# A change to a kernel

A Trainium2 kernel in raw Bass. Each change is traced through the code before it is run; then its result is given, and at the end why.

## The inputs

From the reference program:

~~~python
D_MODEL = 1024
BATCH = 1
SEQ = 512
DEPTH = 1
DEC_BATCH = 8
DEC_SEQ = 8
PAST_LEN = 4096
PAGE_SIZE = 128
D_MIX = D_MODEL
D_POOL = D_MIX // 2
D_CONV = D_MIX - D_POOL
POOL_WINDOWS = (2, 4, 8, 16)
N_POOL_GROUPS = len(POOL_WINDOWS)
POOL_GROUP = D_POOL // N_POOL_GROUPS
POOL_STATE = max(POOL_WINDOWS) - 1
CONV_HEADS = 8
CONV_HEAD_DIM = D_CONV // CONV_HEADS
CONV_W = 3
D_IN = D_POOL + 3 * D_CONV
N_EXPERT_GROUPS = 4
EXPERTS_PER_GROUP = 8
N_EXPERTS = N_EXPERT_GROUPS * EXPERTS_PER_GROUP
TOP_K_IN_GROUP = 2
D_EXPERT = D_MODEL // 2
DEEPNORM_ALPHA = (2.0 * DEPTH) ** 0.25
DEEPNORM_BETA = (8.0 * DEPTH) ** -0.25
LN_EPS = 1e-5
kernel_name = "hymba_pool_shortconv_hiermoe_step"
_drawn_inputs = setup_inputs
def setup_inputs(seed: int = 0) -> dict:
    key = jax.random.key(seed)
    ks = jax.random.split(key, 20)
    f32 = jnp.float32
    nrm = lambda k, shape, s: jax.random.normal(k, shape, f32) * s
    return {
        "x_prompt": nrm(ks[0], (BATCH, SEQ, D_MODEL), 1.0),
        "x_sample": nrm(ks[1], (DEC_BATCH, DEC_SEQ, D_MODEL), 1.0),
        "state_pool": nrm(ks[2], (DEC_BATCH, POOL_STATE, D_POOL), 1.0),
        "state_conv": nrm(ks[3], (DEC_BATCH, CONV_W - 1, D_CONV), 1.0),
        "w_in": nrm(ks[4], (D_MODEL, D_IN), D_MODEL ** -0.5),
        "w_pool_map": nrm(ks[5], (N_POOL_GROUPS, POOL_GROUP, POOL_GROUP), POOL_GROUP ** -0.5),
        "pool_scale": 1.0 + nrm(ks[6], (D_POOL,), 0.02),
        "conv_w": nrm(ks[7], (CONV_W, D_CONV), CONV_W ** -0.5),
        "w_out": nrm(ks[8], (D_MIX, D_MODEL), D_MIX ** -0.5 * DEEPNORM_BETA),
        "ln1_g": 1.0 + nrm(ks[9], (D_MODEL,), 0.02),
        "ln1_b": nrm(ks[10], (D_MODEL,), 0.02),
        "w_group": nrm(ks[11], (D_MODEL, N_EXPERT_GROUPS), D_MODEL ** -0.5),
        "b_group": nrm(ks[12], (N_EXPERT_GROUPS,), 0.01),
        "w_expert": nrm(ks[13], (D_MODEL, N_EXPERTS), D_MODEL ** -0.5),
        "b_expert": nrm(ks[14], (N_EXPERTS,), 0.01),
        "w1": nrm(ks[15], (N_EXPERTS, D_MODEL, D_EXPERT), D_MODEL ** -0.5),
        "w3": nrm(ks[16], (N_EXPERTS, D_MODEL, D_EXPERT), D_MODEL ** -0.5),
        "w2": nrm(ks[17], (N_EXPERTS, D_EXPERT, D_MODEL), D_EXPERT ** -0.5 * DEEPNORM_BETA),
        "ln2_g": 1.0 + nrm(ks[18], (D_MODEL,), 0.02),
        "ln2_b": nrm(ks[19], (D_MODEL,), 0.02),
    }
def setup_inputs(seed=0):
    import zlib
    import numpy as np
    out = dict(_drawn_inputs(seed))
    spreads = {}
    factors = {'pool_scale': 11.355, 'b_group': 8.0, 'b_expert': 22.51, 'ln2_g': 8.368, 'ln2_b': 8.213}
    for name, (base, spread) in spreads.items():
        noise = np.random.default_rng([zlib.crc32(name.encode()), seed]).standard_normal(out[name].shape)
        drawn = base * np.exp(spread * noise) if base else spread * noise
        out[name] = __import__('jax').numpy.asarray(drawn.astype(out[name].dtype))
    for name, factor in factors.items():
        out[name] = (out[name] * factor).astype(out[name].dtype)
    return out
~~~

## The kernel

This version passes the check below. Parts that the changes do not touch are left out, as marked.

~~~python
from contextlib import ExitStack
import concourse.bass as bass
from concourse import mybir
F32 = mybir.dt.float32
F32R = mybir.dt.float32r
BF16 = mybir.dt.bfloat16
I32 = mybir.dt.int32
ALU = mybir.AluOpType
ACT = mybir.ActivationFunctionType
AX = mybir.AxisListType
P = 128
D = 1024
KD = D // P
SEQ = 512
NB, NS = 8, 8
T = SEQ + NB * NS
HALF = T // 2
NT = 5
ROWS = [P, P, P, P, NB * NS]
# ... lines 20 to 28 left out
EG, EPG = 4, 8
E = EG * EPG
NR = EG + E
F = 512
KF = F // P
SLOTS = 64
XTILES = (2 * T) // SLOTS
TILES = E + 1 + XTILES
NQ = (T - 1) // SLOTS
ALPHA = 2.0 ** 0.25
# ... lines 39 to 45 stand in the diff
FH = F // 2
DH = D // 2
KH = KD // 2
B1, B3, BY, BHT = 0, 1, 2, 5
BX, BXT = (3, 6), (4, 7)
BASE = 16512
X_AT = BASE
BLOCKS_AT = X_AT + 4 * NT * D
# ... lines 54 to 60 stand in the diff
    loads = [(kind, t) for t in range(2) for kind in ("w1", "w3", "w2")]
    for m in range(1, PAIRS):
        tiles = [t for t in (2 * m, 2 * m + 1) if t != SHARED + 1]
        loads += [(kind, t) for t in tiles for kind in ("w1", "w3")] + [("w2", t) for t in tiles]
# ... lines 65 to 73 stand in the diff
    ctx = ExitStack()
# ... lines 75 to 80 stand in the diff
        sample_rows = y_sample.rearrange("b s (g d) -> (b s g) d", g=2)
# ... lines 82 to 88 stand in the diff
        for part in ("high", "low"):
            xT.append(at(f"xT_{part}", here, KD, T, dt=F32R))
            here += 4 * KD * T
# ... lines 92 to 96 left out
        wout_part = [[at("w_out_high0", BLOCKS_AT + 4 * 6 * BLK, KD, DP, dt=F32R),
                      at("w_out_low0", BLOCKS_AT + 4 * 7 * BLK, KD, DP, dt=F32R)],
                     [at("w_out_high1", BLOCKS_AT, KD, DP, dt=F32R),
                      at("w_out_low1", BLOCKS_AT + 4 * 8 * BLK, KD, DP, dt=F32R)]]
# ... lines 101 to 115 stand in the diff
            for size in shape[1:]:
# ... lines 117 to 123 stand in the diff
        ye_mem = sb("ye", [P, 2, DH])
        ident = sb("ident", [P, P])
        before_at = small[0]
        before = sb("before", [P, P], BF16)
        order = nc.alloc_sbuf_tensor_at("order", [1, E], I32, offset=before_at)
        ones = sb("ones", [P, P], BF16)
        iota = sb("iota", [P, SLOTS])
# ... lines 131 to 139 left out
        rstd = sb("rstd", [P, NT, 2])
# ... lines 141 to 143 left out
        rel = sb("rel", [P, 2 * NT])
        first_row = sb("first_row", [P, TILES], I32)
# ... lines 146 to 158 stand in the diff
        b_router = ye_flat[:, DP + KD * NR:DP + KD * NR + NR]
        win_a = blocks[:, 7, :].rearrange("p (k c) -> p k c", k=KD)
# ... lines 161 to 176 left out
        pool_rows = ln1[:, 0, 0:DP]
        conv_rows = ln1[:, 0, DP:2 * DP]
# ... lines 179 to 184 stand in the diff
            def take(*shape):
                n = 1
# ... lines 187 to 211 left out
        pos, quot, base, expert, tile_no, col, later, near, last_one = [take(NT * 2) for _ in range(9)]
# ... lines 213 to 217 left out
        over = io_flat[:, 2688:2688 + XTILES * E].rearrange("p (a e) -> p a e", a=XTILES)
        over_n = take(XTILES)
        ps = ctx.enter_context(nc.psum_tensor("ps", [P, 8, 512], F32))
# ... lines 221 to 240 left out
        mix_is_high, mix_is_low = sem("mix_is_high"), sem("mix_is_low")
        wout_is_high, wout_is_low = sem("wout_is_high"), sem("wout_is_low")
# ... lines 243 to 249 stand in the diff
        logits_done, logits_kept = sem("logits_done"), sem("logits_kept")
        diff_ready, exp_ready = sem("diff_ready"), sem("exp_ready")
        mask_ready = sem("mask_ready")
        pos_done, count_done = sem("pos_done"), sem("count_done")
# ... lines 254 to 263 stand in the diff
        h_done, silu_ready, h_ready = sem("h_done"), sem("silu_ready"), sem("h_ready")
        h_turned, hT_ready = sem("h_turned"), sem("hT_ready")
        y_done, y_kept = sem("y_done"), sem("y_kept")
        y_filled = sem("y_filled")
        first_cleared, first_stored = sem("first_cleared"), sem("first_stored")
        prev_cleared = sem("prev_cleared")
        prev_loaded = [sem(f"prev_loaded{w}") for w in range(ZR)]
        prev_added = sem("prev_added")
        final_ready = sem("final_ready")
# ... lines 273 to 278 stand in the diff
        step = sem("step")
        block = ctx.enter_context(nc.Block())
        def wait(eng, semaphore, value):
            if not (isinstance(value, int) and value == 0):
                eng.wait_ge(semaphore, value)
# ... lines 284 to 289 left out
        def _(sp):
            win = w_in.rearrange("(p k) c -> p k c", k=KD)
            wout = w_out.rearrange("(j p) d -> p j d", p=P)
            def load_x(j):
                sp.dma_start(x_tok[0:ROWS[j], j, :], token_rows(x_prompt, x_sample, j)).then_inc(x_loaded[j], 16)
# ... lines 295 to 316 left out
            def load_in(b, w, e):
                src = w[e] if isinstance(e, int) else w[bass.DynSlice(e, 1)].rearrange("e d f -> (e d) f")
                if isinstance(e, int) and e < 2:
                    sp.dma_start(in_block(b).rearrange("p (g c) f -> p g c f", g=2),
                                 src.rearrange("(g p c) f -> p g c f", g=2, c=KH)).then_inc(block_loaded[b], 16)
                else:
                    sp.dma_start(in_block(b), src.rearrange("(p c) f -> p c f", c=KD)).then_inc(block_loaded[b], 16)
            def load_out(b, e):
                src = w2[e] if isinstance(e, int) else w2[bass.DynSlice(e, 1)].rearrange("e f d -> (e f) d")
                sp.dma_start(out_block(b).rearrange("p (g c) d -> p g c d", g=2),
                             src.rearrange("(g p c) d -> p g c d", g=2, c=KF // 2)).then_inc(block_loaded[b], 16)
            for j in range(NT):
                sp.dma_start(first_dram[j * P:j * P + ROWS[j], :], token_rows(x_prompt, x_sample, j)).then_inc(first_cleared, 16)
# ... lines 330 to 336 left out
            sp.dma_start(win_b, wout[:, :, 512:D]).then_inc(wout_loaded[1], 16)
# ... lines 338 to 344 left out
            sp.wait_ge(out_done, NT)
            load_in(6, w1, 2)
            load_in(7, w3, 2)
            sp.wait_ge(out_done, 2 * NT)
# ... lines 349 to 360 stand in the diff
                p = t if t <= SHARED else t - 1
                if p < EARLY:
                    return p
                if t not in chosen:
                    chosen[t] = sp.value_load(order[0:1, p:p + 1], min_val=0, max_val=E - 1)
                return chosen[t]
# ... lines 367 to 378 stand in the diff
                load(n)
            sp.wait_ge(extra_ready, 1)
            n_more = sp.value_load(extra[0:1, XTILES:XTILES + 1], min_val=1, max_val=XTILES + 1)
            with sp.If(n_more > 1):
# ... lines 383 to 391 stand in the diff
            pe.wait_ge(consts_made, 1)
            def turn_x(j):
                r = ROWS[j]
                pe.wait_ge(x_loaded[j], 16)
                for h in range(2):
# ... lines 397 to 399 left out
                    for i in range(4):
                        mm = pe.transpose(ps[:, b, i * r:(i + 1) * r], x_view[0:r, j, 4 * h + i, :], ident[0:r, 0:r])
                    mm.then_inc(x_turned, 1)
            for j in range(4):
                turn_x(j)
            def turn_rows():
                pe.wait_ge(rows_loaded, 80)
                for g in range(NG):
                    mm = pe.transpose(ps[:, 6, g * 120:(g + 1) * 120], pool_rows[0:120, g * P:(g + 1) * P],
                                      ident[0:120, 0:120])
                mm.then_inc(rows_turned, 1)
                for g in range(NG):
                    pe.transpose(ps[:, 7, g * 4:(g + 1) * 4], chan_rows[0:4, g * P:(g + 1) * P], ident[0:4, 0:4])
                    mm = pe.transpose(ps[:, 7, 16 + g * 16:32 + g * 16], conv_rows[0:16, g * P:(g + 1) * P],
                                      ident[0:16, 0:16])
                mm.then_inc(rows_turned, 1)
            def project(c):
# ... lines 417 to 422 left out
                for h in range(2):
# ... lines 424 to 427 left out
                    for i, (a, b) in enumerate(((0, 0), (0, 1), (1, 0))):
                        for k in range(KD):
                            mm = pe.matmul(ps[:, 2 * (c % 2) + h, 0:HALF], w_part[a][:, c % 2, k, :],
# ... lines 431 to 527 left out
            for i in range(NT):
                for j in range(i + 1):
                    mm = pe.matmul(ps[:, 5, i * E:(i + 1) * E], before[:, :] if j == i else ones[:, :], mask[:, j, :],
                                   start=(j == 0), stop=(j == i))
            mm.then_inc(pos_done, 1)
            for j in range(NT):
                mm = pe.matmul(ps[:, 6, 0:E], ones[:, :], mask[:, j, :], start=(j == 0), stop=(j == NT - 1))
            mm.then_inc(count_done, 1)
            def fetch_first(i, before_last=None):
                pe.wait_ge(hot_ready, i + 1)
                if i:
                    pe.wait_ge(xe_kept, i)
                    pe.wait_ge(y_filled, i)
                for j in range(NT):
                    if before_last and j == NT - 1:
                        before_last()
                    for g in range(2):
                        mm = pe.matmul(ps[64 * g:64 * g + 64, BX[0], :], hot_first[:, i, j, :],
                                       x_tok[:, j, g * DH:(g + 1) * DH], start=(j == 0), stop=(j == NT - 1))
                mm.then_inc(fetched, 1)
            def turn_first(i):
                pe.wait_ge(xe_kept, i + 1)
                v = xe[:, 0, :].rearrange("p (q c) -> p c q", c=KH)
# ... lines 551 to 570 stand in the diff
                    mm.then_inc(xe_turned, 1)
            def into_hidden(kind, b, loads, seq, i):
                done, bank = (h1_done, B1) if kind == "w1" else (h_done, B3)
                w = in_block(b)
                wait(pe, silu_ready if kind == "w1" else h_ready, seq)
                pe.wait_ge(block_loaded[b], loads)
                for k in range(KD):
                    x = xeT[:, k, i * SLOTS:(i + 1) * SLOTS]
                    for g in range(2):
                        mm = pe.matmul(ps[64 * g:64 * g + 64, bank, 0:FH], x, w[:, k, g * FH:(g + 1) * FH],
                                       start=(k == 0), stop=(k == KD - 1))
                mm.then_inc(done, 1)
            def turn_hidden(seq):
                pe.wait_ge(h_ready, seq + 1)
                wait(pe, hT_ready, seq)
                v = h_rows.rearrange("p (q c) -> p c q", c=2)
                for c in range(2):
                    mm = pe.transpose(ps[:, BHT, c * P:(c + 1) * P], v[:, c, :], ident[:, :])
                mm.then_inc(h_turned, 1)
            def down(b, loads, seq, halfway=None):
                w = out_block(b)
                pe.wait_ge(block_loaded[b], loads)
                wait(pe, y_kept, seq)
                pe.wait_ge(hT_ready, seq + 1)
                for k in range(KF):
                    if halfway and k == KF // 2:
                        halfway()
                    for g in range(2):
                        mm = pe.matmul(ps[64 * g:64 * g + 64, BY, :], hT[:, k % 2, k // 2 * SLOTS:(k // 2 + 1) * SLOTS],
                                       w[:, k, g * DH:(g + 1) * DH], start=(k == 0), stop=(k == KF - 1))
                mm.then_inc(y_done, 1)
            def first_pair():
                fetch_first(0)
                turn_first(0)
                pe.wait_ge(xeT_ready, 1)
# ... lines 606 to 608 left out
                fetch_first(1, lambda: turn_hidden(0))
                down(2, 16, 0, lambda: turn_first(1))
# ... lines 611 to 620 stand in the diff
                into_hidden("w1", *place("w1", a), a, 0)
                into_hidden("w3", *place("w3", a), a, 0)
                into_hidden("w1", *place("w1", b), b, 1)
                turn_hidden(a)
# ... lines 625 to 632 stand in the diff
                turn_hidden(E)
# ... lines 634 to 643 stand in the diff
                    for g in range(2):
                        mm = pe.matmul(ps[64 * g:64 * g + 64, 7, 0:3 * TILES], hot_col[:, a, :],
                                       slot_val[:, a, :, :].rearrange("p b c -> p (b c)"), start=(a == 0),
                                       stop=(a == 2 * NT - 1))
                mm.then_inc(table_done, 1)
# ... lines 649 to 652 left out
            pe.wait_ge(xeT_ready, 2 * PAIRS + 2)
            last_tile()
            pe.wait_ge(extra_ready, 1)
# ... lines 656 to 665 stand in the diff
            def copy(out, in_, **kw):
                return nc.scalar.activation(out, in_, ACT.Copy, **kw)
# ... lines 668 to 673 left out
            def high_of_w(c):
# ... lines 675 to 681 left out
                copy(w_part[0][:, c % 2, :, :], (win_a, win_b)[part % 2][:, :, g * P:(g + 1) * P]).then_inc(w_high, 1)
# ... lines 683 to 758 left out
            copy(equal_flat[0:NB * CHIST, 0:DP], ps[0:NB * CHIST, 5, :]).then_inc(tail_kept, 1)
# ... lines 760 to 778 left out
            for j in range(NT):
# ... lines 780 to 785 stand in the diff
            act.wait_ge(diff_ready, 2)
            nc.scalar.activation(top[:, 3, :], top[:, 2, :], ACT.Exp).then_inc(exp_ready, 1)
            def silu_of(seq):
                wait(act, h_ready, seq)
                act.wait_ge(h1_done, seq + 1)
                nc.scalar.activation(silu, ps[:, B1, 0:FH], ACT.Silu).then_inc(silu_ready, 1)
            def keep_xe_first(i):
                act.wait_ge(fetched, i + 1)
                copy(xe[:, 0, :], ps[:, BX[0], :]).then_inc(xe_kept, 1)
            def keep_xeT_first(i):
                act.wait_ge(xe_turned, i + 1)
                for h in range(2):
# ... lines 798 to 807 stand in the diff
                    copy(xeT[:, g * KH:(g + 1) * KH, :],
                         ps[:, BXT[g], :].rearrange("p (c s) -> p c s", c=KH)).then_inc(xeT_ready, 1)
            def fill_first():
# ... lines 811 to 860 stand in the diff
                pair(m)
# ... lines 862 to 864 left out
            act.wait_ge(extra_ready, 1)
# ... lines 866 to 876 stand in the diff
        def _(pool):
            g = nc.gpsimd
            g.memset(ident[:, :], 0.0).then_inc(fills_made, 1)
            g.memset(before[:, :], 1.0).then_inc(fills_made, 1)
# ... lines 881 to 914 left out
            def rows_at(idx):
                return bass.IndirectOffsetOnAxis(ap=idx, axis=0)
            def store_first(u, idx):
                return g.indirect_dma_start(out=first_rows[:, :], out_offset=rows_at(idx), in_=ye[u], in_offset=None,
                                            bounds_check=last_row, oob_is_err=False)
            def load_prev(w, idx):
                return g.indirect_dma_start(out=prev[w], out_offset=None, in_=first_rows[:, :], in_offset=rows_at(idx),
                                            bounds_check=last_row, oob_is_err=False)
            def send_prompt(w, idx):
                return g.indirect_dma_start(out=prompt_rows[:, :], out_offset=rows_at(idx), in_=prev[w], in_offset=None,
                                            bounds_check=last_prompt_row, oob_is_err=False)
# ... lines 926 to 931 stand in the diff
            def load(t):
                w = (t - 1) % ZR
                pool.wait_ge(first_stored, 16 * t)
                wait(pool, final_stored[w], 32 * ((t - 1) // ZR))
# ... lines 936 to 940 left out
                send_sample(w, sample_row[:, t:t + 1]).then_inc(final_stored[w], 16)
# ... lines 942 to 960 stand in the diff
            n_more = pool.value_load(extra[0:1, XTILES:XTILES + 1], min_val=1, max_val=XTILES + 1)
            for w in range(ZR):
                pool.wait_ge(final_stored[w], 32 * (E // ZR))
            with pool.If(n_more > 1):
                store(E)
                with pool.Fori(1, n_more) as v:
# ... lines 967 to 973 stand in the diff
                    pool.wait_ge(y_kept, v + (E + 1))
                    pool.sem_inc(issued, 1)
                    store_first(1, row_idx[0][:, 0:1]).then_inc(first_stored, 16)
                    pool.wait_ge(final_ready, v + E)
                    pool.sem_inc(issued, 1)
                    send_prompt(0, row_idx[0][:, 1:2]).then_inc(more_stored, 16)
                    send_sample(0, row_idx[1][:, 0:1]).then_inc(more_stored, 16)
# ... lines 981 to 983 left out
        def _(dve):
# ... lines 985 to 987 left out
            def settled(ins):
                steps[0] += 1
                ins.then_inc(step, 1)
                dve.wait_ge(step, steps[0])
            v.memset(x_tok[ROWS[NT - 1]:P, NT - 1, :], 0.0).then_inc(tile_padded, 1)
            def low_of_x(i):
# ... lines 994 to 997 left out
                v.tensor_tensor(low, ps[:, turn_banks[i], 0:4 * r].rearrange("p (k t) -> p k t", k=4), high,
                                ALU.subtract).then_inc(xT_low, 1)
# ... lines 1000 to 1152 left out
            for k in range(2):
                last = v.tensor_tensor(picked[:, :, k, :].rearrange("p n (g e) -> p n g e", g=EG),
# ... lines 1155 to 1161 left out
            A = 2 * NT
# ... lines 1163 to 1174 left out
            def match_slots(n):
                wait(dve, hot_ready, n)
                wait(dve, rel_moved, n)
                v.tensor_tensor(equal[:, :, :], iota[:, :].unsqueeze(1).to_broadcast([P, A, SLOTS]),
                                rel[:, :].unsqueeze(2).to_broadcast([P, A, SLOTS]), ALU.is_equal).then_inc(matched, 1)
            both = equal[:, :, :].rearrange("p (n k) c -> p n k c", k=2)
            def sum_choices(n, into):
                dve.wait_ge(matched, n + 1)
                v.tensor_tensor(into, both[:, :, 0, :], both[:, :, 1, :], ALU.add).then_inc(hot_ready, 1)
# ... lines 1184 to 1196 stand in the diff
            match_slots(1)
            sum_choices(1, hot_first[:, 1, :, :])
# ... lines 1199 to 1229 left out
            settled(v.scalar_tensor_tensor(last_one, base, float(E - SHARED - 1), last_one, ALU.add, ALU.mult))
            settled(v.scalar_tensor_tensor(base, base, float(E), last_one, ALU.add, ALU.subtract))
# ... lines 1232 to 1239 stand in the diff
            hot4 = hot_tile.rearrange("p (n k) c -> p n k c", k=2)
            val5 = slot_val.rearrange("p (n k) b c -> p n k b c", k=2)
            seq_no = tile_no.rearrange("p (n k) -> p n k", k=2)
            after = later.rearrange("p (n k) -> p n k", k=2)
            for k in range(2):
                last = v.tensor_tensor(after[:, :, k], seq_no[:, :, k], seq_no[:, :, 1 - k], ALU.is_gt)
            settled(last)
            for k in range(2):
                last = v.tensor_tensor(after[:, :, k], after[:, :, k], tokval[:, :], ALU.mult)
            settled(last)
            for k in range(2):
# ... lines 1251 to 1254 left out
                last = v.tensor_tensor(val5[:, :, k, 1, :], hot4[:, :, k, :],
                                       gates[:, :, k].unsqueeze(2).to_broadcast([P, NT, TILES]), ALU.mult)
            last.then_inc(table_rhs_ready, 1)
            dve.wait_ge(table_done, 1)
            token, again = ps[:, 7, 0:TILES], ps[:, 7, 2 * TILES:3 * TILES]
            none, line, far = [past_cnt.rearrange("p e q -> p (e q)")[:, i * TILES:(i + 1) * TILES] for i in range(3)]
            settled(v.tensor_copy(slot_gate[:, :], ps[:, 7, TILES:2 * TILES]))
            def products(seq):
                dve.wait_ge(silu_ready, seq + 1)
                dve.wait_ge(h_done, seq + 1)
                v.scalar_tensor_tensor(h_rows, silu, slot_gate[:, bass.DynSlice(seq, 1)], ps[:, B3, 0:FH],
                                       ALU.mult, ALU.mult).then_inc(h_ready, 1)
# ... lines 1267 to 1275 stand in the diff
                v.tensor_tensor(ye[u], ye[u], ps[:, BY, :], ALU.add).then_inc(y_kept, 1)
            own, other, both_of, gap = mv[:, :], rstd[:, 0, :], rstd[:, 1, :], rstd[:, 2, :]
            def finish(t, u, w, in_order):
                dve.wait_ge(y_kept, t + 1)
                in_order(v.tensor_tensor(prev[w], prev[w], ye[u], ALU.add))
                dve.sem_inc(prev_added, 1)
# ... lines 1282 to 1290 left out
                dve.sem_inc(var_ready, 1)
# ... lines 1292 to 1294 left out
                v.scalar_tensor_tensor(prev[w], prev[w], gap[:, 0:1], ln2[:, 1, :], ALU.mult, ALU.add).then_inc(final_ready, 1)
            def final(t):
                w = (t - 1) % ZR
                dve.wait_ge(prev_loaded[w], 16 * ((t - 1) // ZR + 1))
                if t == 1:
                    dve.wait_ge(ln2_loaded, 64)
                finish(t, t % YR, w, settled)
            products(0)
            v.tensor_scalar(slot_first[:, :], again, 0.0, None, ALU.is_equal)
# ... lines 1304 to 1309 stand in the diff
            settled(v.scalar_tensor_tensor(first_row[:, :], none, FAR, line, ALU.mult, ALU.add))
            settled(v.tensor_scalar(none, far, float(2 * SEQ), FAR, ALU.is_lt, ALU.mult))
# ... lines 1312 to 1318 left out
            v.tensor_scalar(extra[0:1, 0:XTILES], over_n[0:1], float(E - 1), None, ALU.min)
            settled(v.tensor_scalar(near[0:1, 0:1], upto[0:1, E - 1:E], found[0:1], 1.0, ALU.subtract, ALU.add))
# ... lines 1321 to 1333 stand in the diff
                keep_hT(2 * m)
                final(2 * m - 1)
# ... lines 1336 to 1345 stand in the diff
            keep_hT(E)
            final(E - 1)
            add_y(E % YR, E)
            final(E)
# ... lines 1350 to 1363 stand in the diff
                    dve.wait_ge(more_loaded, i * 16)
                    count = [0]
                    def in_order(ins):
                        count[0] += 1
                        ins.then_inc(more_step, 1)
                        dve.wait_ge(more_step, i * 8 + (count[0] - 8))
                        dve.sem_inc(more_seen, 1)
# ... lines 1371 to 1374 left out
def kernel(**inputs):
# ... lines 1376 to 1380 left out
    for name in _INS:
        a = np.ascontiguousarray(inputs[name])
        arrays[f"in_{name}"] = a
        args.append(nc.dram_tensor(f"in_{name}", a.shape, mybir.dt.from_np(a.dtype), kind="ExternalInput").ap())
    for i, shape in enumerate(_OUTS):
        args.append(nc.dram_tensor(f"out_{i}", shape, F32, kind="ExternalOutput").ap())
# ... lines 1387 to 1389 left out
~~~

## The check

Each version is built for the chip and then run in the instruction-level simulator with its race detector on. The run must end, and the outputs must be finite and agree with the reference within bounds. A version can fail by a data race, a semaphore race, a deadlock, NaN or inf, wrong values, a read of memory that it has not written, or a refusal by the build. The simulator fills memory that was never written with NaN and refuses most reads of bytes that still belong to an earlier tile. The race detector takes semaphore waits and drains, with what follows from them, as order. Queue order serves between TensorE's matmuls and transposes, except in the row-tile case below; on another engine it does not order a compute instruction's write after an earlier compute instruction's read, whatever the distance. It also counts as data races, when nothing orders them, two engines on one PSUM bank and 32-partition quadrant, reads included; two matmuls from different row tiles of one tiling mode into one bank and quadrant; and two Pool instructions in which different Q7 cores both read or both write the same 16 partitions, the cores being counted from each operand's start partition. A wait on an engine's compute instruction covers its earlier compute instructions. Most reads of SBUF or PSUM bytes last written under another tensor's name are refused, padding included.

## Change 1, to the kernel above

~~~diff
--- before.py
+++ after.py
@@ -39,7 +39,7 @@
 EPS = 1e-5
 PAIR = 2 * SLOTS
 PAIRS = E // 2
-RING = 8
+EARLY_BLOCKS = 9
 YR, ZR = 4, 4
 FAR = 8192.0
 BLK = KD * F
@@ -54,7 +54,6 @@
 MIX_AT = BLOCKS_AT + 4 * 9 * BLK
 HOT_AT = MIX_AT + 4 * NT * D
 SMALL_AT = HOT_AT + 4 * D
-END_AT = BLOCKS_AT + 4 * 8 * BLK
 EARLY = 4
 SHARED = 8
 def order_of_loads():
@@ -65,9 +64,20 @@
     return loads + [(kind, E) for kind in ("w1", "w3", "w2")]
 LOADS = order_of_loads()
 PLACE = {load: n for n, load in enumerate(LOADS)}
+def homes():
+    block, before = [], []
+    for n in range(len(LOADS)):
+        old = None if n < EARLY_BLOCKS or n == 11 else n - EARLY_BLOCKS if n < 11 else n - EARLY_BLOCKS - 1
+        before.append(old)
+        block.append(n if n < EARLY_BLOCKS else EARLY_BLOCKS if old is None else block[old])
+    return block, before
+HOME, BEFORE = homes()
+LANDED = [16 * HOME[:n + 1].count(b) for n, b in enumerate(HOME)]
 def place(kind, t):
     n = PLACE[kind, SHARED if t == SHARED + 1 else t]
-    return n % RING, 16 * (n // RING + 1)
+    return HOME[n], LANDED[n]
+MORE = [HOME[n] for n in (-3, -2, -1)]
+MORE_LANDED = [16 * HOME.count(b) for b in MORE]
 def build(nc, x_prompt, x_sample, state_pool, state_conv, w_in, w_pool_map, pool_scale, conv_w, w_out,
           ln1_g, ln1_b, w_group, b_group, w_expert, b_expert, w1, w3, w2, ln2_g, ln2_b,
           y_prompt, y_sample, pool_prompt, conv_prompt, pool_sample, conv_sample):
@@ -75,6 +85,7 @@
     with ctx:
         def sem(name):
             return ctx.enter_context(nc.semaphore(name))
+        x1_dram = nc.dram_tensor("x1_rows", (T, D), F32).ap()
         first_dram = nc.dram_tensor("first_outputs", (T, D), F32).ap()
         first_rows = first_dram.rearrange("t (g d) -> (t g) d", g=2)
         prompt_rows = y_prompt[0].rearrange("t (g d) -> (t g) d", g=2)
@@ -82,7 +93,7 @@
         def at(name, offset, *shape, dt=F32):
             return nc.alloc_sbuf_tensor_at(name, [P, *shape], dt, offset=offset)
         x_tok = at("x_tok", X_AT, NT, D)
-        x_low = at("x_low", X_AT, NT, D, dt=F32R)
+        tenth = at("tenth_block", X_AT, BLK)
         blocks = at("blocks", BLOCKS_AT, 9, BLK)
         here = BLOCKS_AT
         xT = []
@@ -101,15 +112,15 @@
         mix_low = at("mix_low", MIX_AT, KD, T, dt=F32R)
         mix_part = [mix_high, mix_low]
         io_flat = at("io", MIX_AT, 6 * D)[:, :]
-        x_high = at("x_high", MIX_AT, NT, D, dt=F32R)
-        hot = at("hot", HOT_AT, NT, PAIR, dt=F32R)
         hot_first = at("hot_first", HOT_AT, 2, NT, SLOTS)
         silu = at("silu", HOT_AT + 4 * NT * PAIR, FH)[:, :]
         final_row = at("final_row", HOT_AT + 4 * NT * PAIR + 4 * FH, TILES, dt=I32)
         sample_row = at("sample_row", HOT_AT + 4 * NT * PAIR + 4 * FH + 224, TILES, dt=I32)
-        prev_mem = at("prev", END_AT, ZR, DH)
-        ln2 = at("ln2", END_AT + 4 * ZR * DH, 2, DH)
-        ye_more = at("ye_more", END_AT + 4 * (ZR + 2) * DH, 2, DH)
+        prev_mem = at("prev", MIX_AT, ZR, DH)
+        ln2 = at("ln2", MIX_AT + 4 * (ZR + 2) * DH, 2, DH)
+        ye_more = at("ye_more", MIX_AT + 4 * (ZR + 4) * DH, 2, DH)
+        xe_odd = at("xe_odd", MIX_AT + 4 * ZR * DH, 2, DH)
+        cleared = at("cleared", MIX_AT, (ZR + 2) * DH)
         small = [SMALL_AT]
         def sb(name, shape, dt=F32):
             offset, n = small[0], {F32: 4, I32: 4, BF16: 2}[dt]
@@ -117,7 +128,11 @@
                 n *= size
             small[0] += (n + 31) // 32 * 32
             return nc.alloc_sbuf_tensor_at(name, shape, dt, offset=offset)
+        equal_at = small[0]
         equal = sb("equal", [P, 2 * NT, SLOTS])
+        token_row = nc.alloc_sbuf_tensor_at("token_row", [P, TILES], I32, offset=equal_at)
+        pair_row = nc.alloc_sbuf_tensor_at("pair_row", [P, PAIRS + 1], I32, offset=equal_at + 224)
+        row_idx = [nc.alloc_sbuf_tensor_at(f"row_idx{j}", [P, 2], I32, offset=equal_at + 320 + 32 * j) for j in range(2)]
         ln1 = sb("ln1", [P, 2, D])
         h_rows = sb("h_rows", [P, FH])[:, :]
         hT = sb("hT", [P, 2, P])[:, :, :]
@@ -146,13 +161,14 @@
         slot_gate = sb("slot_gate", [P, TILES])
         slot_first = sb("slot_first", [P, TILES])
         extra = sb("extra", [1, XTILES + 1], I32)
+        def block_at(b):
+            return tenth[:, :] if b == EARLY_BLOCKS else blocks[:, b, :]
         def in_block(b):
-            return blocks[:, b, :].rearrange("p (k f) -> p k f", k=KD)
+            return block_at(b).rearrange("p (k f) -> p k f", k=KD)
         def out_block(b):
-            return blocks[:, b, :].rearrange("p (k d) -> p k d", k=KF)
+            return block_at(b).rearrange("p (k d) -> p k d", k=KF)
         ye = [ye_mem[:, u, :] for u in range(2)] + [ye_more[:, u, :] for u in range(2)]
         prev = [prev_mem[:, w, :] for w in range(ZR)]
-        row_idx = [rstd[:, j, :].bitcast(I32) for j in (3, 4)]
         ye_flat = ye_mem[:, :, :].rearrange("p a b -> p (a b)")
         w_map = ye_flat[:, 0:NG * P].rearrange("p (g e) -> p g e", g=NG)
         w_router = ye_flat[:, DP:DP + KD * NR].rearrange("p (k c) -> p k c", k=KD)
@@ -179,6 +195,7 @@
         chan_rows = ln1[:, 1, 0:DP]
         counts = equal_flat[:, 0:HIST]
         xe = ln1[:, 0, :].rearrange("p (g d) -> p g d", g=2)
+        xe_of = [xe, xe_odd[:, :, :]]
         xeT = ln1[:, 1, :].rearrange("p (k s) -> p k s", k=KD)
         def router_memory():
             areas = [[3264, NT * D]]
@@ -243,7 +260,8 @@
         tail_turned, tail_kept = sem("tail_turned"), sem("tail_kept")
         tail_stored = sem("tail_stored")
         out_done, out_kept = sem("out_done"), sem("out_kept")
-        x1_ready = sem("x1_ready")
+        x1_ready, x1_stored = sem("x1_ready"), sem("x1_stored")
+        x_fetched = [sem("even_fetched"), sem("odd_fetched")]
         var_ready, std_ready = sem("var_ready"), sem("std_ready")
         x1_turned = sem("x1_turned")
         x1T_ready = sem("x1T_ready")
@@ -254,10 +272,9 @@
         table_rhs_ready = sem("table_rhs_ready")
         table_done, table_ready = sem("table_done"), sem("table_ready")
         extra_ready, order_ready = sem("extra_ready"), sem("order_ready")
-        block_loaded = [sem(f"block_loaded{b}") for b in range(RING)]
+        block_loaded = [sem(f"block_loaded{b}") for b in range(EARLY_BLOCKS + 1)]
         matched, rel_moved = sem("matched"), sem("rel_moved")
         hot_ready = sem("hot_ready")
-        x_high_ready, x_low_ready = sem("x_high_ready"), sem("x_low_ready")
         fetched, xe_kept = sem("fetched"), sem("xe_kept")
         xe_turned, xeT_ready = sem("xe_turned"), sem("xeT_ready")
         h1_done = sem("h1_done")
@@ -273,6 +290,7 @@
         final_stored = [sem(f"final_stored{w}") for w in range(ZR)]
         ln2_loaded = sem("ln2_loaded")
         index_ready = sem("index_ready")
+        more_fetched = sem("more_fetched")
         more_loaded, more_stored = sem("more_loaded"), sem("more_stored")
         more_step, more_seen = sem("more_step"), sem("more_seen")
         issued = sem("issued")
@@ -349,12 +367,13 @@
             load_in(0, w1, 0)
             load_in(3, w1, 1)
             load_in(4, w3, 1)
-            for g in range(2):
-                half = slice(g * DH, (g + 1) * DH)
-                sp.dma_start(ln2[64 * g:64 * g + 64, 0, :], ln2_g[half].partition_broadcast(SLOTS)).then_inc(ln2_loaded, 16)
-                sp.dma_start(ln2[64 * g:64 * g + 64, 1, :], ln2_b[half].partition_broadcast(SLOTS)).then_inc(ln2_loaded, 16)
+            load_in(8, w1, 3)
             def block_free(n):
-                kind, t = LOADS[n - RING]
+                if BEFORE[n] is None:
+                    sp.wait_ge(fetched, 2)
+                    sp.wait_ge(x1_stored, 16 * NT)
+                    return
+                kind, t = LOADS[BEFORE[n]]
                 sp.wait_ge({"w1": h1_done, "w3": h_done, "w2": y_done}[kind], t + 2 if t == SHARED else t + 1)
             chosen = {}
             def expert_of(t):
@@ -367,12 +386,17 @@
             def load(n):
                 kind, t = LOADS[n]
                 if kind == "w2":
-                    load_out(n % RING, expert_of(t))
+                    load_out(HOME[n], expert_of(t))
                 else:
-                    load_in(n % RING, {"w1": w1, "w3": w3}[kind], expert_of(t))
-            for n in range(RING, 3 * EARLY):
+                    load_in(HOME[n], {"w1": w1, "w3": w3}[kind], expert_of(t))
+            for n in range(EARLY_BLOCKS, 3 * EARLY):
                 block_free(n)
                 load(n)
+            sp.wait_ge(table_ready, 1)
+            for g in range(2):
+                half = slice(g * DH, (g + 1) * DH)
+                sp.dma_start(ln2[64 * g:64 * g + 64, 0, :], ln2_g[half].partition_broadcast(SLOTS)).then_inc(ln2_loaded, 16)
+                sp.dma_start(ln2[64 * g:64 * g + 64, 1, :], ln2_b[half].partition_broadcast(SLOTS)).then_inc(ln2_loaded, 16)
             sp.wait_ge(order_ready, 1)
             for n in range(3 * EARLY, len(LOADS)):
                 block_free(n)
@@ -383,9 +407,9 @@
                 with sp.Fori(1, n_more) as v:
                     sp.wait_ge(y_done, v + E)
                     e = sp.value_load(extra[0:1, bass.DynSlice(v - 1, 1)], min_val=0, max_val=E - 1)
-                    load_in(0, w1, e)
-                    load_in(1, w3, e)
-                    load_out(2, e)
+                    load_in(MORE[0], w1, e)
+                    load_in(MORE[1], w3, e)
+                    load_out(MORE[2], e)
         @block.tensor
         def _(pe):
             x_view = x_tok[:, :, :].rearrange("p j (q k) -> p j k q", k=KD)
@@ -551,20 +575,10 @@
                 for c in range(KH):
                     mm = pe.transpose(ps[:, BXT[0], c * P:(c + 1) * P], v[:, c, :], ident[:, :])
                 mm.then_inc(xe_turned, 1)
-            def fetch_pair(m, hot_due, filled, in_between=None):
-                pe.wait_ge(hot_ready, hot_due)
-                pe.wait_ge(y_filled, filled)
-                for g in range(2):
-                    for j in range(NT):
-                        for x in (x_high, x_low):
-                            mm = pe.matmul(ps[:, BX[g], :], hot[:, j, :], x[:, j, g * DH:(g + 1) * DH],
-                                           start=(j == 0 and x is x_high), stop=(j == NT - 1 and x is x_low))
-                    mm.then_inc(fetched, 1)
-                    if in_between and g == 0:
-                        in_between()
             def turn_pair(m):
-                pe.wait_ge(xe_kept, 2 * m + 2)
-                v = xe.rearrange("p g d -> p (g d)").rearrange("p (q c) -> p c q", c=KD)
+                pe.wait_ge(x_fetched[m % 2], 16 * ((m + 1) // 2))
+                pe.wait_ge(xeT_ready, 2 * m)
+                v = xe_of[m % 2].rearrange("p g d -> p (g d)").rearrange("p (q c) -> p c q", c=KD)
                 for g in range(2):
                     for c in range(KH):
                         mm = pe.transpose(ps[:, BXT[g], c * P:(c + 1) * P], v[:, g * KH + c, :], ident[:, :])
@@ -611,10 +625,10 @@
                 pe.wait_ge(xeT_ready, 2)
                 into_hidden("w1", 3, 16, 1, 1)
                 into_hidden("w3", 4, 16, 1, 1)
-                pe.wait_ge(x_low_ready, NT)
                 pe.wait_ge(table_ready, 1)
-                fetch_pair(1, 4, 2, lambda: turn_hidden(1))
-                down(5, 16, 1, lambda: turn_pair(1))
+                turn_hidden(1)
+                turn_pair(1)
+                down(5, 16, 1)
             def pair(m):
                 a, b = 2 * m, 2 * m + 1
                 pe.wait_ge(xeT_ready, 2 * m + 2)
@@ -625,8 +639,8 @@
                 into_hidden("w3", *place("w3", b), b, 1)
                 down(*place("w2", a), a)
                 turn_hidden(b)
-                fetch_pair(m + 1, 2 * m + 4, 2 * m + 2)
-                down(*place("w2", b), b, lambda: turn_pair(m + 1))
+                turn_pair(m + 1)
+                down(*place("w2", b), b)
             def last_tile():
                 into_hidden("w1", *place("w1", E), E, 0)
                 into_hidden("w3", *place("w3", E), E, 0)
@@ -634,10 +648,10 @@
                 down(*place("w2", E), E)
             def extra_tile(v):
                 s = E + v
-                into_hidden("w1", 0, 16 * (v + 12), s, 0)
-                into_hidden("w3", 1, 16 * (v + 12), s, 0)
+                into_hidden("w1", MORE[0], v * 16 + MORE_LANDED[0], s, 0)
+                into_hidden("w3", MORE[1], v * 16 + MORE_LANDED[1], s, 0)
                 turn_hidden(s)
-                down(2, 16 * (v + 12), s)
+                down(MORE[2], v * 16 + MORE_LANDED[2], s)
             def token_table():
                 pe.wait_ge(table_rhs_ready, 1)
                 for a in range(2 * NT):
@@ -656,10 +670,14 @@
             n_more = pe.value_load(extra[0:1, XTILES:XTILES + 1], min_val=1, max_val=XTILES + 1)
             with pe.If(n_more > 1):
                 with pe.Fori(1, n_more) as v:
-                    m = v + PAIRS
-                    fetch_pair(m, v + (2 * PAIRS + 2), v + E)
-                    turn_pair(m)
-                    pe.wait_ge(xeT_ready, 2 * m + 2)
+                    pe.wait_ge(more_fetched, v * 16)
+                    pe.wait_ge(xeT_ready, v * 2 + 2 * PAIRS)
+                    view = xe.rearrange("p g d -> p (g d)").rearrange("p (q c) -> p c q", c=KD)
+                    for g in range(2):
+                        for c in range(KH):
+                            mm = pe.transpose(ps[:, BXT[g], c * P:(c + 1) * P], view[:, g * KH + c, :], ident[:, :])
+                        mm.then_inc(xe_turned, 1)
+                    pe.wait_ge(xeT_ready, v * 2 + (2 * PAIRS + 2))
                     extra_tile(v)
         @block.scalar
         def _(act):
@@ -780,6 +798,7 @@
                 if j + 1 < NT:
                     deviation(j + 1, ROWS[j + 1], eps[:, 0:1])
                 act.wait_ge(x1_ready, j + 1)
+                act.dma_start(x1_dram[j * P:j * P + ROWS[j], :], x_tok[0:ROWS[j], j, :]).then_inc(x1_stored, 16)
                 keep_x1T(j)
             act.wait_ge(diff_ready, 1)
             nc.scalar.activation(g_exp, g_tmp, ACT.Exp).then_inc(exp_ready, 1)
@@ -798,10 +817,6 @@
                     last = copy(xeT[:, h * KH:(h + 1) * KH, i * SLOTS:(i + 1) * SLOTS],
                                 ps[:, BXT[0], :].rearrange("p (c g s) -> p c g s", c=KH, g=2)[:, :, h, :])
                 last.then_inc(xeT_ready, 1)
-            def keep_xe(m):
-                for g in range(2):
-                    act.wait_ge(fetched, 2 * m + g + 1)
-                    copy(xe[:, g, :], ps[:, BX[g], :]).then_inc(xe_kept, 1)
             def keep_xeT(m):
                 for g in range(2):
                     act.wait_ge(xe_turned, 2 * m + g + 1)
@@ -811,50 +826,40 @@
                 copy(ye[0], ps[:, BX[0], :]).then_inc(y_filled, 1)
             def fill_second():
                 nc.scalar.activation(ye[1], ps[:, BX[0], :], ACT.Identity, scale=slot_first[:, 1:2]).then_inc(y_filled, 1)
-            def fill_y(u, i, t):
+            def fill_y(u, x, i, t):
                 for g in range(2):
-                    half = slice(64 * g, 64 * g + 64)
-                    last = nc.scalar.activation(ye[u][half, :], ps[64 * i:64 * i + 64, BX[g], :], ACT.Identity,
+                    last = nc.scalar.activation(ye[u][64 * g:64 * g + 64, :], x[64 * i:64 * i + 64, g, :], ACT.Identity,
                                                 scale=slot_first[64 * i:64 * i + 64, bass.DynSlice(t, 1)])
                 last.then_inc(y_filled, 1)
             def y_free(t):
                 if t >= YR:
                     act.wait_ge(first_stored, 16 * (t - YR + 1))
                     wait(act, prev_added, t - YR)
-            def high_of_x1(j):
-                copy(x_high[:, j, :], x_tok[:, j, :]).then_inc(x_high_ready, 1)
             def spread(t):
                 act.wait_ge(var_ready, t + NT)
                 nc.scalar.activation(std[:, :], rstd[:, 1, 1:2], ACT.Sqrt, bias=eps[:, 1:2]).then_inc(std_ready, 1)
             def fill_pair(m):
-                for i in range(2):
+                act.wait_ge(x_fetched[m % 2], 16 * ((m + 1) // 2))
+                for i in range(1 if m == PAIRS else 2):
                     y_free(2 * m + i)
-                    fill_y((2 * m + i) % YR, i, 2 * m + i)
+                    fill_y((2 * m + i) % YR, xe_of[m % 2], i, 2 * m + i)
             def pair(m):
                 s = 2 * m
                 silu_of(s)
                 silu_of(s + 1)
                 spread(s - 1)
-                keep_xe(m + 1)
                 keep_xeT(m + 1)
-                if m + 1 < PAIRS:
-                    fill_pair(m + 1)
-                else:
-                    y_free(E)
-                    fill_y(E % YR, 0, E)
+                fill_pair(m + 1)
                 spread(s)
             keep_xe_first(0)
             fill_first()
             keep_xeT_first(0)
             silu_of(0)
             act.wait_ge(table_ready, 1)
-            for j in range(NT):
-                high_of_x1(j)
             keep_xe_first(1)
             fill_second()
             keep_xeT_first(1)
             silu_of(1)
-            keep_xe(1)
             keep_xeT(1)
             fill_pair(1)
             for m in range(1, PAIRS):
@@ -866,11 +871,11 @@
             n_more = act.value_load(extra[0:1, XTILES:XTILES + 1], min_val=1, max_val=XTILES + 1)
             with act.If(n_more > 1):
                 with act.Fori(1, n_more) as v:
-                    keep_xe(v + PAIRS)
                     keep_xeT(v + PAIRS)
+                    act.wait_ge(more_fetched, v * 16)
                     act.wait_ge(first_stored, (v + E) * 16)
                     act.wait_ge(prev_added, v + (E - 1))
-                    fill_y(1, 0, v + E)
+                    fill_y(1, xe, 0, v + E)
                     silu_of(v + E)
                     spread(v + E)
         @block.gpsimd
@@ -926,6 +931,13 @@
             def send_sample(w, idx):
                 return g.indirect_dma_start(out=sample_rows[:, :], out_offset=rows_at(idx), in_=prev[w], in_offset=None,
                                             bounds_check=last_sample_row, oob_is_err=False)
+            def fetch(m):
+                pool.wait_ge(xe_turned, 2 * m - 2)
+                pool.wait_ge(y_filled, 2 * m - 2)
+                rows_of(xe_of[m % 2], pair_row[:, m:m + 1]).then_inc(x_fetched[m % 2], 16)
+            def rows_of(x, idx):
+                return g.indirect_dma_start(out=x.rearrange("p g d -> p (g d)"), out_offset=None, in_=x1_dram[:, :],
+                                            in_offset=rows_at(idx), bounds_check=last_token, oob_is_err=False)
             def store(t):
                 pool.wait_ge(y_kept, t + 1)
                 store_first(t % YR, first_row[:, t:t + 1]).then_inc(first_stored, 16)
@@ -942,19 +954,24 @@
             last_row = pool.to_reg(2 * T - 1)
             last_prompt_row = pool.to_reg(2 * SEQ - 1)
             last_sample_row = pool.to_reg(2 * NB * NS - 1)
-            pool.wait_ge(out_done, 2 * NT)
-            g.memset(prev_mem[:, :, :], 0.0).then_inc(prev_cleared, 1)
+            last_token = pool.to_reg(T - 1)
             pool.wait_ge(table_ready, 1)
+            g.memset(cleared[:, :], 0.0).then_inc(prev_cleared, 1)
             pool.wait_ge(prev_cleared, 1)
+            pool.wait_ge(x1_stored, 16 * NT)
+            fetch(1)
             pool.wait_ge(first_cleared, 16 * NT)
             store(0)
             load(1)
+            fetch(2)
             store(1)
             load(2)
             for t in range(2, E):
                 store(t)
                 send(t - 1)
                 load(t + 1)
+                if t % 2 == 0 and t // 2 + 2 <= PAIRS:
+                    fetch(t // 2 + 2)
             send(E - 1)
             send(E)
             pool.wait_ge(extra_ready, 1)
@@ -967,7 +984,12 @@
                     g.tensor_copy(row_idx[0][:, 0:1], first_row[:, bass.DynSlice(v + E, 1)]).then_inc(index_ready, 1)
                     g.tensor_copy(row_idx[0][:, 1:2], final_row[:, bass.DynSlice(v + E, 1)]).then_inc(index_ready, 1)
                     g.tensor_copy(row_idx[1][:, 0:1], sample_row[:, bass.DynSlice(v + E, 1)]).then_inc(index_ready, 1)
-                    pool.wait_ge(index_ready, v * 3)
+                    g.tensor_copy(row_idx[1][:, 1:2], token_row[:, bass.DynSlice(v + E, 1)]).then_inc(index_ready, 1)
+                    pool.wait_ge(index_ready, v * 4)
+                    pool.wait_ge(xe_turned, v * 2 + 2 * PAIRS)
+                    pool.wait_ge(y_filled, v + E)
+                    pool.sem_inc(issued, 1)
+                    rows_of(xe, row_idx[1][:, 1:2]).then_inc(more_fetched, 16)
                     pool.wait_ge(first_stored, (v + E) * 16)
                     pool.sem_inc(issued, 1)
                     load_prev(0, row_idx[0][:, 1:2]).then_inc(more_loaded, 16)
@@ -1184,13 +1206,6 @@
             def move_rel(n):
                 dve.wait_ge(matched, n + 1)
                 v.tensor_scalar(rel[:, :], rel[:, :], -float(SLOTS), None, ALU.add).then_inc(rel_moved, 1)
-            def make_hot(m, last=False):
-                wait(dve, fetched, 2 * m)
-                for i in range(2):
-                    match_slots(2 * m + i)
-                    if not (last and i):
-                        move_rel(2 * m + i)
-                    sum_choices(2 * m + i, hot[:, :, i * SLOTS:(i + 1) * SLOTS])
             match_slots(0)
             move_rel(0)
             sum_choices(0, hot_first[:, 0, :, :])
@@ -1232,8 +1247,6 @@
             settled(v.tensor_tensor(base, base, near, ALU.subtract))
             settled(v.scalar_tensor_tensor(tile_no, quot, 0.0, base, ALU.is_gt, ALU.mult))
             settled(v.tensor_tensor(tile_no, tile_no, near, ALU.add))
-            settled(v.scalar_tensor_tensor(rel[:, :], tile_no, float(SLOTS), col, ALU.mult, ALU.add))
-            v.tensor_scalar(rel[:, :], rel[:, :], -2.0 * SLOTS, None, ALU.add).then_inc(rel_moved, 1)
             v.tensor_tensor(hot_col, row(iota[:, :], A), col.unsqueeze(2).to_broadcast([P, A, SLOTS]), ALU.is_equal)
             settled(v.tensor_tensor(hot_tile, row(iota[:, 0:TILES], A),
                                     tile_no.unsqueeze(2).to_broadcast([P, A, TILES]), ALU.is_equal))
@@ -1267,9 +1280,6 @@
             def keep_hT(seq):
                 dve.wait_ge(h_turned, seq + 1)
                 v.tensor_copy(hT, ps[:, BHT, 0:2 * P].rearrange("p (c s) -> p c s", c=2)).then_inc(hT_ready, 1)
-            def low_of_x1(j):
-                dve.wait_ge(x_high_ready, j + 1)
-                v.tensor_tensor(x_low[:, j, :], x_tok[:, j, :], x_high[:, j, :], ALU.subtract).then_inc(x_low_ready, 1)
             def add_y(u, seq):
                 dve.wait_ge(y_filled, seq + 1)
                 dve.wait_ge(y_done, seq + 1)
@@ -1304,6 +1314,13 @@
             v.tensor_copy(line, token)
             settled(v.tensor_scalar(far, again, 2.0, row_shift[:, :], ALU.mult, ALU.add))
             settled(v.scalar_tensor_tensor(far, slot_first[:, :], FAR, far, ALU.mult, ALU.add))
+            settled(v.tensor_scalar(none, line, 0.0, FAR, ALU.is_equal, ALU.mult))
+            settled(v.scalar_tensor_tensor(none, line, -1.0, none, ALU.add, ALU.add))
+            v.tensor_copy(token_row[:, :], none)
+            for i in range(2):
+                half = slice(64 * i, 64 * i + 64)
+                last = v.tensor_copy(pair_row[half, :], none[half, i:i + 2 * PAIRS + 1:2])
+            settled(last)
             settled(v.tensor_tensor(none, line, again, ALU.is_equal))
             v.tensor_copy(final_row[:, :], far)
             settled(v.tensor_scalar(line, line, 2.0, row_shift[:, :], ALU.mult, ALU.add))
@@ -1321,13 +1338,9 @@
             settled(v.tensor_copy(extra[0:1, XTILES:XTILES + 1], near[0:1, 0:1]))
             dve.sem_inc(extra_ready, 1)
             dve.sem_inc(table_ready, 1)
-            make_hot(1)
             add_y(0, 0)
-            for j in range(NT):
-                low_of_x1(j)
             products(1)
             keep_hT(1)
-            make_hot(2)
             add_y(1, 1)
             for m in range(1, PAIRS):
                 products(2 * m)
@@ -1336,10 +1349,6 @@
                 products(2 * m + 1)
                 add_y(2 * m % YR, 2 * m)
                 keep_hT(2 * m + 1)
-                if m < PAIRS - 2:
-                    make_hot(m + 2)
-                elif m == PAIRS - 2:
-                    make_hot(PAIRS, True)
                 final(2 * m)
                 add_y((2 * m + 1) % YR, 2 * m + 1)
             products(E)
@@ -1350,14 +1359,6 @@
             n_more = dve.value_load(extra[0:1, XTILES:XTILES + 1], min_val=1, max_val=XTILES + 1)
             with dve.If(n_more > 1):
                 with dve.Fori(1, n_more) as i:
-                    dve.wait_ge(fetched, (i + PAIRS) * 2)
-                    dve.wait_ge(rel_moved, i + E)
-                    dve.wait_ge(hot_ready, i + (E + 1))
-                    v.tensor_tensor(equal[:, :, :], iota[:, :].unsqueeze(1).to_broadcast([P, A, SLOTS]),
-                                    rel[:, :].unsqueeze(2).to_broadcast([P, A, SLOTS]), ALU.is_equal).then_inc(matched, 1)
-                    dve.wait_ge(matched, i + (E + 2))
-                    v.tensor_scalar(rel[:, :], rel[:, :], -float(SLOTS), None, ALU.add).then_inc(rel_moved, 1)
-                    v.tensor_tensor(hot[:, :, 0:SLOTS], both[:, :, 0, :], both[:, :, 1, :], ALU.add).then_inc(hot_ready, 1)
                     products(i + E)
                     keep_hT(i + E)
                     add_y(1, i + E)
~~~

### Trace

1. Diff in order.
 - Constants: `RING` becomes `EARLY_BLOCKS = 9`; `END_AT` is gone; `homes()`, `HOME`, `BEFORE`, `LANDED`, `MORE` are new.
 - Memory: new DRAM `x1_rows`; `tenth` over `x_tok`; `prev`, `xe_odd`, `ln2`, `ye_more`, `cleared` at `MIX_AT`; `token_row`, `pair_row`, `row_idx` inside `equal`.
 - Semaphores: `x1_stored`, two `x_fetched` and `more_fetched` are new; the `x_high`/`x_low` pair is removed.
 - SP: `load_in(8, w1, 3)`, new `block_free`, `ln2` loads later.
 - PE: `fetch_pair` removed, `turn_pair` reads `xe_of`.
 - ACT: stores x1, fills `ye` from SBUF.
 - Pool: `fetch`, a memset of `cleared`, and a fourth index copy.
 - DVE: `make_hot` and `low_of_x1` removed, `pair_row` made.

2. Ring. LOADS has 6 + 14*6 + 3 + 3 = 96 entries. n=0..8 sit in blocks 0..8. n=9 (w3 of 3) goes to block 0, n=10 (w2 of 2) to block 1, n=11 (w2 of 3) to block 9. From n=12 the home is that of n-10: 2, 3, 4, 5, 6, 7, 8, 0, 1, 9. The last three, 93 to 95, are blocks 3, 4, 5. Block 3 holds n=3, 13, ..., 93, ten loads, so MORE_LANDED is 160 and v=1 waits for 176. Correct. A load waits for the consumer of n-10, which PE reaches before it needs load n, and the tile 8/9 case keeps `t + 2`. No cycle.

3. Does block 9 overwrite live x_tok? BLK is 4096 words and `x_tok` is 5120, so it fits. `sp.wait_ge(fetched, 2)` covers the last `fetch_first`; `sp.wait_ge(x1_stored, 16 * NT)` covers five DMAs of 16. The DVE reader `low_of_x1` is deleted. Closed. Block 8 is loaded after `out_done` reached 2*NT, when the w_out parts have been read.

4. MIX_AT layout in units of DH: prev 0-4, xe_odd 4-6, ln2 6-8, ye_more 8-10. Ten units are 5120 words, exactly NT*D, ending at HOT_AT. Router scratch lies here too. Its DVE users end with settled instructions before `dve.sem_inc(table_ready, 1)`; the PE reads of the table operands precede `table_done`. Pool, SP and ACT (`fill_pair(1)`) all start here after `table_ready`. Ordered.

5. Index rows. token_row is 51*4 = 204 bytes, below 224; pair_row is 17*4 = 68, ending at 292, below 320. `none[half, i:i + 33:2]` gives 17 columns for i=0 and i=1. `equal` is last read by `sum_choices(1)`, ahead of many settled waits. An empty slot has line 0, so it gets 0 - 1 + 8192 = 8191, above last_token 575: its row is skipped by `bounds_check`. A real token keeps line - 1, in range if `tokval` is one-based; its defining line is left out.

6. Fetch handshake. fetch(1) waits for 0 and 0. fetch(2) writes `xe` after xe_turned 2 and y_filled 2, so after `turn_first(1)`. fetch(3) writes `xe_odd` after xe_turned 4 and y_filled 4, which follow `turn_pair(1)` and `fill_pair(1)`. x_fetched[1] is awaited at 16 for m=1 and 32 for m=3; x_fetched[0] at 16 for m=2 and 128 for m=16. Each later increment follows both waiters. Neither a data race nor a semaphore race.

7. Does Pool's order deadlock? fetch(3) follows store(2), send(1), load(3). Those need y_kept 3, final(1) and first_stored 48. PE reaches down(2) before `turn_pair(3)` in pair(2), ACT's spread(1) precedes fill_pair(2), and fetch(2) stands before store(1). It moves. At t=28 the last fetch, 16, is issued.

8. PSUM. `turn_pair(m)` waits `xeT_ready` 2m before writing banks 4 and 7. For m=1 bank 7 also held the token table; `pe.wait_ge(table_ready, 1)` comes after DVE read it. xeT is rewritten by ACT only after the PE transposes, which follow the earlier hidden matmuls. Closed.

9. Extra loop. v=1: Pool waits index_ready 4, xe_turned 34, y_filled 33. turn_pair(16) gives 34 and the single fill of tile 32 gives 33. PE waits xeT_ready 34, then 36. ACT waits more_fetched 16 before filling `ye[1]`. The removed DVE block left no waiter on hot_ready behind. Consistent.

10. Who writes the skipped rows, and under which name? `rows_of(xe_of[1], ...)` leaves rows with index 8191 untouched. Tiles 2 and 3 have 64 slots each against 1152/32 = 36 choices per expert on average, so empty slots in tiles 2 and 3 are nearly certain. For even m the bytes are `ln1` memory, written before through `ln1` views. For `xe_odd` the only earlier writer after the scratch is `g.memset(cleared[:, :], 0.0)`, a different tensor, "cleared". `turn_pair(1)` then transposes all 128 partitions of `xe_odd`, and `fill_y` reads them too. Values would be zero, so no NaN arises, but the bytes were last written under another tensor's name.

11. The same holds for `prev`. The old `g.memset(prev_mem[:, :, :], 0.0)` wrote under the name "prev"; that line is gone. `load_prev` skips rows whose final index is FAR-based, and `in_order(v.tensor_tensor(prev[w], prev[w], ye[u], ALU.add))` reads every partition. Those rows were last written as "cleared". Could the indirect DMA count as writing its whole destination? The index and `oob_is_err=False` mean skipped rows receive no bytes; the Trainium skill does not say how such rows are accounted.

12. Weighing. Ring counts, handshakes, PSUM and the extra loop close. What stays open is the zero fill through the alias `cleared`, read as `xe_odd` and `prev`. It would be met first at `fill_pair(1)`, on every schedule with empty slots. The forecast is a refused read of bytes that belong to another tensor; the remaining doubt is whether a skipping DMA takes over its whole destination.

Verdict before the run: it reads memory that it has not written, or goes out of bounds (chance of passing: 36 in 100).

### Result

The version passed the check. It also gave the right result on a Trainium2 chip.

## Why change 1 passed

A near version failed with a data race:

~~~text
RaceCondition: Single-core race (core 0)
WRITE(tenth_block_50) without proper synchronization with prior op READ(x_tok_49) that updates x1_stored to 16, but this WRITE only waited on x1_stored >= 0. Both are SDMA packets (numbered per (queue, engine) ring, over the whole run, in the order their producers registered them): prior is packets on HWDGE queue of Activation (qActDynamicHW) engines 0,1,2,3,4,5,6,7,8,9,10,11,12,13,14,15 (#4 on engine 0); current is packets on HWDGE queue of SP (qSPDynamicHW) engines 0,1,2,3,4,5,6,7,8,9,10,11,12,13,14,15 (#41 on engine 0): different DMA queues, and nothing but a waited semaphore orders packets [cut]
[cut]
~~~

From that version to this one:

~~~diff
--- before.py
+++ after.py
@@ -372,4 +372,5 @@
                 if BEFORE[n] is None:
                     sp.wait_ge(fetched, 2)
+                    sp.wait_ge(x1_stored, 16 * NT)
                     return
                 kind, t = LOADS[BEFORE[n]]
~~~

The easiest place to break is the tenth weight block. `tenth = at("tenth_block", X_AT, BLK)` lies on `x_tok`, and load n=11 (w2 of tile 3) is the first to write it.

Two kinds of late reader remain. PE reads `x_tok` in `fetch_first`, which `sp.wait_ge(fetched, 2)` covers. The change adds another: `act.dma_start(x1_dram[...], x_tok[...]).then_inc(x1_stored, 16)`, five DMAs issued from Activation. `fetched` says nothing of their completion. Only `sp.wait_ge(x1_stored, 16 * NT)`, at 80, orders the SP write after all five reads.

The near version lacks exactly that line. Its message names WRITE(tenth_block_50) on the SP queue against READ(x_tok_49) on the Activation queue, waited on only as `x1_stored >= 0`. The deciding rule is in the message (nothing but a waited semaphore orders packets of different queues), and the Trainium skill's DMA page agrees: issuing engines share the DMA engines, and the ordering an author has is the full completion count. The old DVE reader `low_of_x1` is gone, so no third wait is needed. Later loads into block 9 wait for the consumer of the load ten places earlier.

The passing version also gave the right result on the chip; the near version on a chip is not run.

The trace in hindsight. Step 3 closed the real risk. The forecast went wrong in steps 10 to 12. They claimed that rows skipped by `bounds_check` in `xe_odd` and `prev` would be refused because `g.memset(cleared[:, :], 0.0)` wrote them under another name.

Step 11 asked whether the indirect DMA counts as writing its whole destination, left it open, and step 12 still ranked the refusal first. The printed code gave a hint: every read of `xe_odd` comes after an indirect DMA whose `out` is all of it, every read of a slot `prev[w]` comes after one whose `out` is that whole slot, and the memset sits before all of them, only supplying finite bytes. Likely the checker credits the whole destination; the pass shows only that no refusal occurs, not the mechanism. The passing version has this aliased zero fill.

Step 10's "nearly certain" empty slots rest on an average of 36, not on a run. The ring counts of step 2 and the semaphore values of steps 6 and 9 recount correctly.

To carry over. When a change puts a weight buffer over a tensor and also adds a DMA that reads that tensor from another engine's queue, check that the first overwrite waits for the full completion count of those DMAs, besides the compute readers.
